# A change to a kernel

A Trainium2 kernel in Tile. Each change is traced through the code before it is run; then its result is given, and at the end why.

## The inputs

From the reference program:

~~~python
D_MODEL = 1024
BATCH = 1
SEQ = 1024
DEPTH = 1
EPS = 1e-6
POOL_WINDOWS = (2, 4, 8, 16)
N_POOL_GROUPS = len(POOL_WINDOWS)
POOL_WIDTH = D_MODEL // 2
POOL_GC = POOL_WIDTH // N_POOL_GROUPS
HEAD_DIM = 64
N_Q_HEADS = (D_MODEL // 2) // HEAD_DIM
N_KV_HEADS = 2
GROUP = N_Q_HEADS // N_KV_HEADS
ATTN_WIDTH = N_Q_HEADS * HEAD_DIM
KV_WIDTH = N_KV_HEADS * HEAD_DIM
WINDOW = 128
BLOCK = 128
NEG_INF = -1e30
ROPE_THETA = 500000.0
ROT_DIM = HEAD_DIM // 4
N_BRANCHES = 2
GATE_WIDTH = N_BRANCHES * D_MODEL
IN_SPLITS = (POOL_WIDTH, POOL_WIDTH + ATTN_WIDTH, POOL_WIDTH + ATTN_WIDTH + KV_WIDTH,
             POOL_WIDTH + ATTN_WIDTH + 2 * KV_WIDTH)
IN_WIDTH = POOL_WIDTH + ATTN_WIDTH + 2 * KV_WIDTH + GATE_WIDTH
D_FF = 4 * D_MODEL
kernel_name = "hybrid_pool_swa_sink_gated_block"
_drawn_inputs = setup_inputs
def setup_inputs(seed: int = 0) -> dict:
    key = jax.random.key(seed)
    ks = jax.random.split(key, 16)
    nrm = jax.random.normal
    f32 = jnp.float32
    def gain(k):
        return 1.0 + 0.1 * nrm(k, (DEPTH, D_MODEL), f32)
    return {
        "x": nrm(ks[0], (BATCH, SEQ, D_MODEL), f32),
        "g_mix_pre": gain(ks[1]),
        "w_in": nrm(ks[2], (DEPTH, D_MODEL, IN_WIDTH), f32) * D_MODEL ** -0.5,
        "b_in": 0.02 * nrm(ks[3], (DEPTH, IN_WIDTH), f32),
        "w_pool": nrm(ks[4], (DEPTH, N_POOL_GROUPS, POOL_GC, POOL_GC), f32) * POOL_GC ** -0.5,
        "pool_scale": 1.0 + 0.1 * nrm(ks[5], (DEPTH, POOL_WIDTH), f32),
        "attn_sinks": 0.5 * nrm(ks[6], (DEPTH, N_Q_HEADS), f32),
        "w_branch_pool": nrm(ks[7], (DEPTH, POOL_WIDTH, D_MODEL), f32) * POOL_WIDTH ** -0.5,
        "w_branch_attn": nrm(ks[8], (DEPTH, ATTN_WIDTH, D_MODEL), f32) * ATTN_WIDTH ** -0.5,
        "w_out": nrm(ks[9], (DEPTH, D_MODEL, D_MODEL), f32) * D_MODEL ** -0.5,
        "g_mix_post": gain(ks[10]),
        "g_mlp_pre": gain(ks[11]),
        "w_up": nrm(ks[12], (DEPTH, D_MODEL, D_FF), f32) * D_MODEL ** -0.5,
        "w_down": nrm(ks[13], (DEPTH, D_FF, D_MODEL), f32) * D_FF ** -0.5,
        "g_mlp_post": gain(ks[14]),
    }
def setup_inputs(seed=0):
    import zlib
    import numpy as np
    out = dict(_drawn_inputs(seed))
    spreads = {}
    factors = {'b_in': 3.3, 'attn_sinks': 8.0}
    for name, (base, spread) in spreads.items():
        noise = np.random.default_rng([zlib.crc32(name.encode()), seed]).standard_normal(out[name].shape)
        drawn = base * np.exp(spread * noise) if base else spread * noise
        out[name] = __import__('jax').numpy.asarray(drawn.astype(out[name].dtype))
    for name, factor in factors.items():
        out[name] = (out[name] * factor).astype(out[name].dtype)
    return out
~~~

## The kernel

This version passes the check below. Parts that the changes do not touch are left out, as marked.

~~~python
import numpy as np
from contextlib import ExitStack, nullcontext
import concourse.bass as bass
import concourse.tile as tile
from concourse import mybir
from concourse._compat import with_exitstack
F32 = mybir.dt.float32
F32R = mybir.dt.float32r
AF = mybir.ActivationFunctionType
ALU = mybir.AluOpType
AX = mybir.AxisListType
P = 128
S = 1024
D = 1024
NT = S // P
NK = D // P
# ... lines 17 to 19 left out
NH = 8
HD = 64
ROT = 16
THETA = 500000.0
F = 4096
NF = F // P
HEAD_ORDER = (0, 4, 1, 5, 2, 6, 3, 7)
# ... lines 27 to 44 stand in the diff
    cp = ctx.enter_context(tc.tile_pool(name="cp", bufs=1))
    bcp = ctx.enter_context(tc.tile_pool(name="bcp", bufs=2))
    st = ctx.enter_context(tc.tile_pool(name="st", bufs=3))
    wp = ctx.enter_context(tc.tile_pool(name="wp", bufs=6))
    sp = ctx.enter_context(tc.tile_pool(name="sp", bufs=3))
    psa_pool = tc.tile_pool(name="psa", bufs=1, space=bass.MemoryType.PSUM)
    psum = {"pool": psa_pool.__enter__(), "bufs": {"sc": 2, "mm": 4}}
    z_dram, y_dram, u_dram, s_dram = (spill[i:j] for i, j in ((0, 16), (16, 20), (20, 24), (24, 28)))
    cnt = [0]
    def nm(s):
        cnt[0] += 1
        return f"{s}_{cnt[0]}"
    def stage(shape):
        return st.tile([P] + shape, F32, tag="st", name=nm("st"))
    def wslot(shape):
        return wp.tile([P] + shape, F32R, tag="wh", name=nm("wh"))
    yp_pool = tc.tile_pool(name="yy", bufs=4, side="right")
    yy = yp_pool.__enter__()
    ga_ = ctx.enter_context(tc.tile_pool(name="ga", bufs=6))
    ap_pool = tc.tile_pool(name="ap", bufs=1)
    ap_ = ap_pool.__enter__()
    def at(tag, bufs, shape, dt=F32):
        return ap_.tile([P] + shape, dt, tag=tag, name=nm(tag), bufs=bufs)
    def bank(tag, shape=None):
        return psum["pool"].tile([P] + (shape or [512]), F32, tag=tag, name=nm(tag), bufs=psum["bufs"][tag])
    def small(n=8, tag="sm"):
        return sp.tile([P, n], F32, tag=tag, name=nm(tag))
    def flat(t):
        return t.rearrange("p a b -> p (a b)")
    def f32(ap):
        return ap.bitcast(F32)
    def split(hi, lo, src, eng=dve, first=None):
        if first is None:
            act.copy(hi, src)
        else:
            first.tensor_copy(hi, src)
        return eng.tensor_tensor(lo, src, f32(hi), ALU.subtract)
    def rsqrt(out_r, sums, n):
        s = small()
        act.activation(s[:, :n], sums, AF.Sqrt, scale=1.0 / D, bias=eps)
        ms = small()
        dve.tensor_scalar(ms[:, :n], sums, 1.0 / D, EPS, ALU.mult, ALU.add)
        r = small()
        dve.reciprocal(r[:, :n], s[:, :n])
        t = small()
        if n == 1:
            dve.scalar_tensor_tensor(t[:, :1], r[:, :1], r[:, :1], ms[:, :1], ALU.mult, ALU.mult)
        else:
            dve.tensor_tensor(t[:, :n], r[:, :n], r[:, :n], ALU.mult)
            dve.tensor_tensor(t[:, :n], t[:, :n], ms[:, :n], ALU.mult)
        dve.tensor_scalar(t[:, :n], t[:, :n], -0.5, 1.5, ALU.mult, ALU.add)
        dve.tensor_tensor(out_r, r[:, :n], t[:, :n], ALU.mult)
# ... lines 97 to 116 left out
    cst = cp.tile([P, C_N], F32, name="cst")
    vec = cp.tile([P, V_N], F32, name="vec")
    snk = cp.tile([P, NH], F32, name="snk")
    nsnk = cp.tile([P, NH], F32, name="nsnk")
    r1 = cp.tile([P, NT], F32, name="r1")
    eps = cp.tile([P, 1], F32, name="eps")
    zeros = nc.const_aps.tensor(0.0, [P, 512], F32).bitcast(F32R)
    ws_first = stage([768])
    nc.scalar.dma_start(ws_first[:, :512], w_qkv[0][:, :512])
    dve.memset(eps, EPS)
    pad = sp.tile([P, 32], F32, name="pad", bufs=1)
    dve.memset(pad, NEG)
    warm = small(1, "warm")
    act.activation(warm, eps, AF.Identity)
    ident = cst[:, C_ID:C_ID + P]
    from_prev = cst[:, C_MASK:C_MASK + P].bitcast(mybir.dt.uint32)
    own_t = cst[:, C_MASK + P:C_MASK + 2 * P]
    neg = pad[:, :1]
    def bcast(src, n):
        t = bcp.tile([P, 1024], F32, tag="bc", name=nm("bc"))
        nc.sync.dma_start(t[:, :n], src.unsqueeze(0).broadcast_to([P, n]))
        return t
    xpool = tc.tile_pool(name="xp", bufs=16, side="right", reuse_waits="tile")
# ... lines 140 to 223 stand in the diff
        a, b = pre[h] = stage([2, 2, 256]), stage([2, 2, 256])
        for t, c in ((a, 0), (b, 2)):
            for i in range(2):
                nc.sync.dma_start(t[:, i].rearrange("p m (k n) -> p m k n", n=P),
                                  w_ba[4 * h + i:4 * h + i + 3:2, :, c:c + 2, :].rearrange("m p k n -> p m k n"))
    def presum(h):
        (a11, a21), (a12, a22) = ([flat(t[:, i]) for i in range(2)] for t in pre[h])
# ... lines 231 to 239 left out
    def presum_store(h):
        a, b = pre.pop(h)
        for j, t in enumerate((b[:, 1], a[:, 0], b[:, 0], a[:, 1])):
            nc.sync.dma_start(s_dram[2 * h:2 * h + 2, :, 256 * j:256 * j + 256].rearrange("m p c -> p m c"), t)
    presum_load(0)
    khi = at("khi", 1, [S], F32R)
# ... lines 246 to 298 stand in the diff
    def wide(ap):
        return ap.unsqueeze(1).unsqueeze(1).broadcast_to([P, 2, 2, P])
    def score_all(n):
        for g in range(2):
            score(n, g)
    def score(n, g):
        qt = qts[n]
        k0 = max(n - 1, 0) * P
        nk = 2 * P if n else P
        if g == 0:
            scores[n] = at("s8", 3, [2, 4, P])
        s4 = scores[n][:, :, 2 * g:2 * g + 2, :]
        sb = bank("sc", [2, 2, 256])
        for i in range(2):
            m = 2 * g + i
            for j, (qx, kx) in enumerate(((0, klo), (1, khi), (0, khi))):
                for kv in range(2):
                    r = slice(kv * HD, (kv + 1) * HD)
                    pe.matmul(sb[:, kv, i, :nk], qt[r, qx, m * P:(m + 1) * P], kx[r, k0:k0 + nk],
                              start=j == 0, stop=j == 2)
        act.copy(s4, sb[:, :, :, nk - P:nk])
        prev[n, g] = s4, sb[:, :, :, :P] if n else wide(neg)
    prev, soft = {}, {}
    def score_prev(n, g):
        s4, other = prev.pop((n, g))
        dve.copy_predicated(s4, wide(from_prev), other)
    def softmax_max(n):
        s8 = scores[n].rearrange("p a b k -> p (a b) k")
# ... lines 327 to 331 left out
    def softmax_exp(n, heads):
        s8, nmx, es, den = soft[n]
# ... lines 334 to 337 left out
    def softmax_scale(n):
        s8, nmx, es, den = soft.pop(n)
# ... lines 340 to 343 left out
    def attend_t(n):
        s8 = scores.pop(n)
        pt = [at("s4", 4, [NH, P], F32R) for _ in range(2)]
        bs = bank("sc", [2, 4, P])
        for kv in range(2):
# ... lines 349 to 352 left out
    def attend_own(n):
        if n:
            pt = probs[n][0]
            pc = [at("s4", 4, [NH, P], F32R) for _ in range(2)]
            for t, s in zip(pc, pt):
                dve.tensor_tensor(t, f32(s), own_t.unsqueeze(1).broadcast_to([P, NH, P]), ALU.mult)
            probs[n] = pt, pc
    WINDOW = ((HD, 0), (3 * HD, 4 * HD))
    def attend_v(n):
        pt, pc = probs.pop(n)
        yt = yy.tile([P, 2, 512], F32, tag="y", name=nm("yt"))
        vp = ((vs[n - 1], pt), (dvs[n], pc)) if n else ((vs[0], pt),)
        yb = bank("sc", [2, 512])
        mms = [(kv, v, p, ph) for v, p in vp for ph in range(2) for kv in range(2)]
        for j, (kv, v, p, ph) in enumerate(mms):
            c = WINDOW[kv][ph]
            pe.matmul(yb[:, kv], v[:, c:c + P], p[ph][:, 4 * kv:4 * kv + 4].rearrange("p i q -> p (i q)"),
                      start=j < 2, stop=j >= len(mms) - 2)
        act.copy(flat(yt), flat(yb))
        for kv in range(2):
            attend_store(nc.sync, n, yt, kv, kv)
        halves[n] = yt
    halves = {}
    def attend_store(q, n, yt, kv, h, **how):
        q.dma_start(y_dram[:, kv * HD:(kv + 1) * HD, n * P:(n + 1) * P].rearrange("m p q -> p m q"),
                    yt[h * HD:(h + 1) * HD, kv, :].rearrange("p (m q) -> p m q", q=P), **how)
    def attend_sum(n):
# ... lines 380 to 390 stand in the diff
        hi, lo = wslot(shape), wslot(shape)
        split(hi, lo, ws)
        return hi, lo
    def mm_fm(bs, whi, wlo, rhs, nk):
        for k in range(nk):
            for th in range(2):
                for hl in range(2):
                    pe.matmul(bs[th], whi[:, k, :], rhs(k, hl, th), start=k == 0 and hl == 0, stop=False)
            for th in range(2):
                pe.matmul(bs[th], wlo[:, k, :], rhs(k, 0, th), start=False, stop=k == nk - 1)
    def xr(k, hl, th):
        return xs_[k][th][:, hl, :]
    OPERAND = {1: "B11", 2: "B21", 3: "B22", 4: "T4", 5: "T1", 6: "T2", 7: "T3"}
    class Pairs:
        def __init__(self, src, big, result, close_first, close0, close1, close_third):
            self.src, self.big, self.result = src, big, result
# ... lines 407 to 411 left out
        def load(self, f, t=None):
            t = stage([NK, P]) if t is None else t
            nc.sync.dma_start(t, self.src[f])
            self.raw[f] = t
        def operand(self, p, i):
            r0, r1_ = self.raw[2 * p], self.raw.get(2 * p + 1)
            if i in (5, 6, 3):
                if p not in self.sums:
                    self.sums[p] = ga_.tile([P, 2, 4, P], F32, tag="ga", name=nm("ws"))
                    dve.tensor_tensor(self.sums[p][:, 0], r1_[:, :4], r1_[:, 4:], ALU.add)
                src, s2 = self.sums[p][:, 0], self.sums[p][:, 1]
                if i == 6:
                    dve.tensor_tensor(s2, src, r0[:, :4], ALU.subtract)
                    src = s2
                elif i == 3:
                    src = r0[:, 4:]
                    dve.tensor_tensor(src, src, s2, ALU.subtract)
            elif i == 7:
                src = r0[:, :4]
                dve.tensor_tensor(src, r0[:, :4], r1_[:, :4], ALU.subtract)
            else:
                src = r0[:, :4] if i == 1 else r0[:, 4:] if i == 2 else r1_[:, 4:]
# ... lines 434 to 436 left out
        def both(self, p, i, j, src, tile_):
            hi, lo = tile_([2, 4, P]), tile_([2, 4, P])
# ... lines 439 to 442 left out
            t = self.sums[p] = ga_.tile([P, 2, 4, P], F32, tag="ga", name=nm("ws"))
# ... lines 444 to 457 left out
        def mm(self, b, p, i, kts=range(4), after=False):
# ... lines 459 to 472 left out
        def start(self, p, b, src=None):
# ... lines 474 to 534 left out
    def ar(shape):
        return ga_.tile([P] + shape, F32R, tag="ga", name=nm("ar"))
    def half(p, i):
        if i == 1:
            gt.f0[p] = ga_.tile([P, S], F32, tag="ga", name=nm("f0"))
# ... lines 540 to 549 left out
        act.copy(f[:, 512:] if i == 1 else f[:, :512], b)
        if i == 2:
            nc.sync.dma_start(f_spill(p), gt.f0.pop(p))
    def load_wb(gi):
        ws = stage([D])
        nc.sync.dma_start(ws, w_bp[gi])
        sc = vec[:, V_PS + gi:V_PS + gi + 1]
        def high():
            wb[gi] = wslot([D]), wslot([D])
            act.activation(wb[gi][0], ws, AF.Identity, scale=sc)
        def low():
            dve.scalar_tensor_tensor(wb[gi][1], ws, sc, f32(wb[gi][0]), ALU.mult, ALU.subtract)
        (lazy if gi > 1 else between[0]).extend((high, low))
    def wb_mm(gi):
        whi, wlo = wb[gi]
        t = ga_.tile([P, D], F32, tag="ga", name=nm("wt"))
        bs = [bank("mm") for _ in range(2)]
        for dj, b in enumerate(bs):
            if dj:
                yield 3 * 0.227
            for j, (ph, w) in enumerate(((0, whi), (1, whi), (0, wlo))):
                pe.matmul(b, wpts[0][:, ph, gi, :], w[:, dj * 512:(dj + 1) * 512], start=j == 0, stop=j == 2)
        for dj, b in enumerate(bs):
            act.copy(t[:, dj * 512:(dj + 1) * 512], b)
        nc.sync.dma_start(wbp_dram[:, :, gi, :].rearrange("m c n -> c m n"), t.rearrange("c (m n) -> c m n", n=P))
        yield 3 * 0.227
    wpts = []
    spilled = (8, 9, 0, 1, 2, 3, 4, 5)
# ... lines 578 to 603 stand in the diff
            if j == 0:
                between[0].append(lambda: gt.operand(*steps[1]))
                between[0].append(lambda: gt.operand(*steps[2]))
            between[0].append(lambda j=j: gt.operand(*steps[j + 3]))
            if i == 1:
                gt.load(2 * steps[j + 4][0])
# ... lines 610 to 612 left out
            yield from half(p, i)
            if j % 4 == 3:
                flush(lazy)
                yield from wb_mm(gi)
    stream = others()
    owed = [0.0]
    def fill(t):
        owed[0] += t
        while owed[0] > 0:
            c = next(stream, None)
            if c is None:
                owed[0] = 0.0
                return
            owed[0] -= c
    chains = {}
    def chain_start(gi):
        f = chains[gi][0]
        act.activation(f, f, AF.Identity, bias=vec[:, V_BU + gi:V_BU + gi + 1])
        chains[gi] = f, 1
    def chain_steps(gis):
        for gi in gis:
            f, step = chains[gi]
            w = WINDOWS[gi]
            if gi % 2 == 0:
                t = g32([S])
# ... lines 638 to 644 stand in the diff
            dve.tensor_copy(t[:, :step], f[:, :step])
            if step == 1:
                chain_u.append((gi, f))
            chains[gi] = t, 2 * step
    chain_u = []
    def chain_neg():
        if chain_u:
            gi, f = chain_u.pop(0)
            act.activation(f, f, AF.Identity, scale=-1.0 * WINDOWS[gi])
            nc.scalar.dma_start(u_dram[gi], f)
    pool_raw = {}
    def pool_diff(gi):
        w, (t, step) = WINDOWS[gi], chains.pop(gi)
        dve.scalar_tensor_tensor(t[:, :w - 1], t[:, :w - 1], 1.0 * w, cst[:, C_CNT:C_CNT + w - 1], ALU.mult, ALU.mult)
        nc.gpsimd.dma_start(t, u_dram[gi], accum_op=ALU.add)
        pool_raw[gi] = t
    def pool_split(gi, tile_):
        hi, lo = ysp[gi] = [flat(tile_([2, 512])) for _ in range(2)]
        t, r = pool_raw.pop(gi), 1.0 / WINDOWS[gi]
        act.activation(hi, t, AF.Identity, scale=r)
        dve.scalar_tensor_tensor(lo, t, r, f32(hi), ALU.mult, ALU.subtract)
    def gate_first(f, b):
        act.copy(f, b)
    def gate_close(m, f):
        gate_finish(m, f)
    def gate_finish(m, f):
        dve.tensor_tensor(f, f, rb, ALU.mult)
# ... lines 672 to 676 left out
        act.activation(f, f, AF.Sigmoid, bias=vec[:, V_BG + m:V_BG + m + 1])
# ... lines 678 to 682 left out
    def gate_result():
        return flat(yy.tile([P, 2, 512], F32, tag="y", name=nm("z")))
# ... lines 685 to 687 left out
    def load_x(kt, place):
        for k in (kt, 4 + kt):
            t = place()
            nc.sync.dma_start(t, xt[k])
            raw_x.setdefault(kt, []).append(t)
    def scale_gate(kt):
        a = raw_x[kt][0]
        act.activation(a, a, AF.Identity, scale=vec[:, V_G + kt:V_G + kt + 1])
    def sum_gate(kt):
        gb = vec[:, V_G + 4 + kt:V_G + 5 + kt]
        a0, a1, b0, b1 = (t[:, th * 512:(th + 1) * 512] for t in raw_x[kt] for th in range(2))
# ... lines 699 to 702 left out
    def split_gate(kt, place):
        for names, src in zip((("T1", "T3"), ("T4", "T2")), raw_x.pop(kt)):
            hi, lo = place(), place()
            split(flat(hi), flat(lo), src)
            for i, n in enumerate(names):
                gt.X[n][kt] = hi[:, i, :], lo[:, i, :]
    for kt in range(4):
        for n, (k, th) in (("B11", (kt, 0)), ("B21", (4 + kt, 0)), ("B22", (4 + kt, 1))):
# ... lines 711 to 744 stand in the diff
        softmax_exp(0, range(3, 8))
        score_prev(1, 0)
# ... lines 747 to 753 stand in the diff
        wpts.append(wpt)
        fill(3.7)
        for n in range(NT):
            attend_t(n)
            attend_own(n)
            if n == 0:
                presum(1)
            flush(due[0])
            if n + 1 < NT:
                early = 1.0 if n > 2 else 0.0
                softmax_exp(n + 1, range(4))
                fill(early)
                softmax_exp(n + 1, range(4, 8))
# ... lines 767 to 772 stand in the diff
                hurry[0] = False
            else:
                fill(4.0)
                split_gate(0, lambda: xp.tile([P, 2, 512], F32R, tag="x", name=nm("T")))
            if n == 6:
                scale_gate(0)
# ... lines 779 to 784 left out
            hurry[0] = n < NT - 3
            fill(1.2 if n < NT - 1 else 0.0)
            hurry[0] = False
            if n + 2 < NT:
                score_all(n + 2)
                if n == 0:
                    presum(1)
                score_prev(n + 2, 0)
                score_prev(n + 2, 1)
            if n == 2:
# ... lines 795 to 804 stand in the diff
            if n + 2 < NT:
                softmax_max(n + 2)
            if n:
                attend_sum(n - 1)
        gt.sums56(8)
        gt.sums37(8)
        fill(1e3)
# ... lines 812 to 816 left out
        attend_sum(NT - 1)
    ap_pool.__exit__(None, None, None)
    psa_pool.__exit__(None, None, None)
    psum["pool"] = ctx.enter_context(tc.tile_pool(name="ps", bufs=4, space=bass.MemoryType.PSUM,
                                                reuse_waits="tile"))
    psum["bufs"] = {"at": 4, "mm": 4}
    gp_pool = tc.tile_pool(name="gp", bufs=17, reuse_waits="tile")
# ... lines 824 to 828 left out
    def g_place():
        return g32([S])
    def load_f0(p):
        f = gt.f0[p] = ga_.tile([P, S], F32, tag="ga", name=nm("f0")) if 1 <= p <= 7 else g32([S])
# ... lines 833 to 835 left out
    def xp_tile(shape):
        return xp.tile([P] + shape, F32R, tag="x", name=nm("wx"))
# ... lines 838 to 840 left out
    with tc.manual_schedule(engines={mybir.EngineType.PE, mybir.EngineType.DVE, mybir.EngineType.Activation,
                                     mybir.EngineType.SP}):
        load_x(1, g_place)
        load_x(2, g_place)
        gt.m1(6, bank("mm"), ga_.tile([P, S], F32, tag="ga", name=nm("f0")))
        gt.split37(8, wslot)
        gt.split56(8, wslot)
        gt.m1(7, bank("mm"), ga_.tile([P, S], F32, tag="ga", name=nm("f0")))
# ... lines 849 to 859 left out
        held = g32([2, 512])
# ... lines 861 to 912 left out
    def attn_lo(name, o):
        hi, lo = attn[name]
# ... lines 915 to 922 left out
        act.activation(flat(t), flat(t), AF.Identity, scale=-1.0)
# ... lines 924 to 928 left out
    def yp_tile(shape):
        return xp.tile([P] + shape, F32R, tag="x", name=nm("yp"))
# ... lines 931 to 936 left out
    with tc.manual_schedule(engines=MANUAL):
# ... lines 938 to 942 left out
        gt.mm(gt.chain[0], 0, 6, after=True)
# ... lines 944 to 949 left out
        gt.mm(gt.chain[0], 0, 7, after=True)
# ... lines 951 to 1024 left out
        hi = wslot([NK, P])
        act.copy(flat(hi), flat(ba_sums[p]))
        ba_sums[p] = ba_sums[p], hi
    def ba_sums_lo(p):
        q, hi = ba_sums.pop(p)
        lo = wslot([NK, P])
        dve.tensor_tensor(flat(lo), flat(q), flat(f32(hi)), ALU.subtract)
        ba_put(p, (5, 6, 3, 7), hi, lo)
    def ba_mm(b, p, i, after=False):
# ... lines 1034 to 1044 left out
        ba_mm(b, p, 2, after=True)
        dve.tensor_tensor(z[:, U], z[:, U], b, ALU.mult)
    def ba_m6(p):
        ba_f[p] = ga_.tile([P, S], F32, tag="ga", name=nm("fv"))
# ... lines 1049 to 1061 left out
        ba_mm(b, p, 4, after=True)
# ... lines 1063 to 1065 left out
        ba_mm(b, p, 3, after=True)
        dve.tensor_tensor(f, f, b, ALU.add)
        dve.tensor_tensor(z[:, V], z[:, V], f, ALU.mult)
    with tc.manual_schedule(engines=MANUAL):
# ... lines 1070 to 1080 left out
        gt.mm(c, 6, 4, after=True)
# ... lines 1082 to 1084 left out
        gt.mm(e, 6, 3, after=True)
# ... lines 1086 to 1100 left out
        gt.mm(b7, 7, 4, after=True)
# ... lines 1102 to 1108 left out
        gt.mm(b5, 7, 3, after=True)
# ... lines 1110 to 1161 left out
        act.activation(dst, src, AF.Identity, scale=-1.0)
# ... lines 1163 to 1166 left out
    def merged(m):
        zp = zm[m]
        first, second = zp[:, :512], zp[:, 512:]
        if m < 4:
            if m % 2 == 0:
                s3raw.append(ga_.tile([P, 2, 512], F32, tag="ga", name=nm("s3")))
# ... lines 1173 to 1180 left out
    def sum4(k):
        first = zm[4 + k][:, :512]
# ... lines 1183 to 1185 left out
    def wo_split(name, c, src, tile_):
        hi, lo = tile_(name + "h"), tile_(name + "l")
# ... lines 1188 to 1199 left out
    def wo_early(name):
        return yy.tile([P, D], F32R, tag="y", name=nm(name))
    def wraw(shape):
        return wp.tile([P] + shape, F32, tag="wh", name=nm("qr"))
# ... lines 1204 to 1214 left out
        for th in range(2):
# ... lines 1216 to 1220 left out
    with tc.manual_schedule(engines=MANUAL):
# ... lines 1222 to 1251 left out
    xqpool = tc.tile_pool(name="xq", bufs=4, side="right", reuse_waits="tile")
    xq = xqpool.__enter__()
    opool = tc.tile_pool(name="wo", bufs=12, side="right", reuse_waits="tile")
# ... lines 1255 to 1258 left out
    junk_b = bcp.tile([P, D], F32, tag="bc", name="junk_b")
# ... lines 1260 to 1273 left out
    def wo_mm(bs, a, w, after=False):
# ... lines 1275 to 1330 left out
        tmp = ga_.tile([P, 2, 512], F32, tag="ga", name=nm("tt"))
# ... lines 1332 to 1334 left out
        act.activation(t3, b12, AF.Identity, scale=g1)
# ... lines 1336 to 1344 left out
    def both_splits(n1, n2, kt, src):
        hi, lo = (yy.tile([P, 2, 512], F32R, tag="y", name=nm(n1)) if kt == 0 else
                  fp.tile([P, 2, 512], F32R, tag="T", name=nm(n1)) for _ in range(2))
# ... lines 1348 to 1355 left out
    def up_close0(m, f):
        act.activation(f[:, 512:], f[:, 512:], AF.Relu)
        act.activation(f, f, AF.Square)
        def store():
# ... lines 1360 to 1363 left out
            s4 = (g32([S]) if m < 2 * NF0 else bcp.tile([P, S], F32, tag="bc", name=nm("s4")))
# ... lines 1365 to 1388 left out
            else:
                q.dma_start(fd[:, 0, :], f[:, :512])
                hi, lo = g[:, :512], f[:, 512:]
# ... lines 1392 to 1394 left out
            def last_part():
                hi, lo = s4[:, :512], s4[:, 512:]
# ... lines 1397 to 1425 left out
    with tc.manual_schedule(engines=MANUAL):
# ... lines 1427 to 1443 left out
        def s12(k):
            hi, lo = gr([D]), gr([D])
# ... lines 1446 to 1482 left out
    with tc.manual_schedule(engines={mybir.EngineType.PE}):
# ... lines 1484 to 1536 left out
    fpool = tc.tile_pool(name="fp", bufs=12, side="right", reuse_waits="tile")
# ... lines 1538 to 1552 left out
        up.m1(p, bank("mm"), bcp.tile([P, S], F32, tag="bc", name=nm("f0")) if p < 6 else None)
# ... lines 1554 to 1556 left out
    with tc.manual_schedule(engines={mybir.EngineType.PE}):
# ... lines 1558 to 1616 left out
    up.rest(0, ga_.tile([P, S], F32, tag="ga", name="f1_first"), b6, b7, bank("at"), done=(6, 7),
            b4=bank("mm"))
    for p in range(1, NP):
        first = p < NF0
# ... lines 1621 to 1670 left out
    rpool = tc.tile_pool(name="rp", bufs=16, side="right", reuse_waits="tile")
    rp = rpool.__enter__()
    dl = ctx.enter_context(tc.tile_pool(name="dl", bufs=16, reuse_waits="tile"))
# ... lines 1674 to 1683 left out
    def held(name, dt=F32):
# ... lines 1685 to 1690 left out
    def later(name, s_):
# ... lines 1692 to 1742 left out
        tt = res["T", s_] = (bcp.tile([P, 4, 256], F32, tag="bc", name=nm("T")) if s_ == NS - 1 else
                             dl.tile([P, 4, 256], F32, tag="x", name=nm("T"), bufs=9))
# ... lines 1745 to 1761 left out
    PARTS = {1: (0, 0, 2, 0), 2: (0, 2, 2, 2), 3: (1, 2, 2, 3), 4: (0, 3, 3, 3), 5: (1, 0, 3, 0), 6: (1, 1, 3, 2),
# ... lines 1763 to 1767 left out
    def quarters_mm(i, s_):
# ... lines 1769 to 1778 left out
        for q in order:
            fs, fk, ws, wk = PARTS[q]
            for t in range(2):
                for j, (fh, wh) in enumerate(PASSES):
                    pe.matmul(part[q][:, t, :], o[fs][fh][:, fk, t * P:(t + 1) * P], o[ws][wh][:, wk, :],
                              start=q not in onto and (s_, t, j) == (0, 0, 0), stop=(s_, t, j) == (NS - 1, 1, 2),
                              skip_group_check=q in onto)
# ... lines 1786 to 1802 left out
    def down_mm(i, s_, bs, after, order, last=(NS - 1, 1)):
# ... lines 1804 to 1810 left out
        squared.append(act.activation(junk, v, AF.Square, scale=ROOT_D, accum_out=sq[:, dj, n:n + 1]))
# ... lines 1812 to 1901 left out
        for name, first, n in LOADS:
# ... lines 1903 to 1938 left out
    def down_step(j, i, s_):
# ... lines 1940 to 1975 left out
        for t in range(4):
            if i == 1:
                act.copy(u[t], bs[t])
            elif i == 2:
                act.copy(c11[t], bs[t])
            elif i == 4:
                n = 4 + t
                late = [(s2, k2, t2) for s2, t2 in LATE_ORDER[t] for k2 in range(2)]
                if t == 3:
                    down_mm(i, s_, bs, False, late[:-2], late[-3])
                    with tc.manual_schedule(engines=CORE):
# ... lines 1987 to 1994 left out
    with tc.manual_schedule(engines={mybir.EngineType.DVE}):
        for j in range(1, AHEAD):
            operands(*steps[j])
        for j, step in enumerate(steps[:-1]):
            down_step(j, *step)
    down_step(len(steps) - 1, *steps[-1])
    rpool.__exit__(None, None, None)
def _layout(inputs):
    a = {k: np.asarray(v) for k, v in inputs.items()}
# ... lines 2004 to 2011 stand in the diff
    x = a["x"][0]
    consts = np.zeros((P, C_N), f)
    consts[:, C_ID:C_ID + P] = np.eye(P, dtype=f)
    consts[:, C_MASK:C_MASK + P] = np.triu(np.ones((P, P), f), 1)
# ... lines 2016 to 2023 stand in the diff
        b_in[:512].reshape(4, P).T,
# ... lines 2025 to 2030 stand in the diff
        ("x", x.reshape(NT, P, D)),
# ... lines 2032 to 2042 stand in the diff
        ("w_bp", a["w_branch_pool"][0].reshape(4, P, D)),
        ("w_ba", fm(a["w_branch_attn"][0].reshape(NH, HD, D)[list(HEAD_ORDER)].reshape(512, D), 8)),
        ("w_o", a["w_out"][0].reshape(NK, P, D)),
        ("w_up", fm(a["w_up"][0], NF)),
        ("w_dn", a["w_down"][0].reshape(NF, P, D)),
    ]
def kernel(**inputs):
# ... lines 2050 to 2053 left out
    for name, arr in _layout(inputs):
        arrays[f"in_{name}_dram"] = np.ascontiguousarray(arr)
        args.append(nc.dram_tensor(f"in_{name}_dram", arr.shape, F32, kind="ExternalInput").ap())
    x1 = nc.dram_tensor("x1_dram", (NT, P, D), F32, kind="Internal").ap()
    spill = nc.dram_tensor("spill_dram", (28, P, S), F32, kind="Internal").ap()
    wbp = nc.dram_tensor("wbp_dram", (8, P, 4, P), F32, kind="Internal").ap()
    fd = nc.dram_tensor("f_dram", (NF // 2, P, 9, 512), F32, kind="Internal").ap()
    out = nc.dram_tensor("out_0_dram", (NT, P, D), F32, kind="ExternalOutput").ap()
    with tile.TileContext(nc) as tc:
        block_kernel(tc, *args, x1, spill, wbp, fd, out)
    r = run_bass_kernel_spmd(nc, [arrays], core_ids=[0])
    return r.results[0]["out_0_dram"].reshape(1, S, D)
~~~

## The check

Each version is built for the chip and then run in the instruction-level simulator with its race detector on. The run must end, and the outputs must be finite and agree with the reference within bounds. A version can fail by a data race, a semaphore race, a deadlock, NaN or inf, wrong values, a read of memory that it has not written, or a refusal by the build. The simulator fills memory that was never written with NaN and refuses most reads of bytes that still belong to an earlier tile. Tile gives a tile its slot at its first write; tiles of one tag take their slots in the order in which the code first writes them, while other ready work may be reordered; a deadlock over slots is found when the kernel is built.

## Change 1, to the kernel above

~~~diff
--- before.py
+++ after.py
@@ -27,18 +27,17 @@
 PASSES = ((0, 0), (0, 1), (1, 0))
 C_ID = 0
 C_MASK = C_ID + P
-C_COS = C_MASK + 2 * P
-C_SIN = C_COS + NT * 8
-C_CNT = C_SIN + NT * 8
+C_CNT = C_MASK + 2 * P
 C_N = C_CNT + 16
 V_G = 0
 V_BU = V_G + 8
 V_BG = V_BU + 4
 V_PS = V_BG + 16
 V_ONE = V_PS + 4
-V_N = V_ONE + 1
+V_BQ = V_ONE + 1
+V_N = V_BQ + 6
 @with_exitstack
-def block_kernel(ctx: ExitStack, tc, xt, x, consts, vecs, sinks, b_qkv, g_post, g_mlp, g_mlp_post,
+def block_kernel(ctx: ExitStack, tc, xt, x, consts, vecs, sinks, rot, g_post, g_mlp, g_mlp_post,
                  w_qkv, w_u, w_g, w_pool, w_bp, w_ba, w_o, w_up, w_dn, x1_dram, spill, wbp_dram, f_dram, out):
     nc = tc.nc
     act, dve, pool, pe = nc.scalar, nc.vector, nc.gpsimd, nc.tensor
@@ -140,84 +139,90 @@
     xp = xpool.__enter__()
     xs_ = []
     wq, wkv = [], []
-    def mm_q(n, k, bq):
-        for j, (xh, h) in enumerate(PASSES):
-            pe.matmul(bq, xs_[k][n // 4][:, xh, n % 4 * P:(n % 4 + 1) * P], wq[k][:, h, :],
-                      start=k == 0 and j == 0, stop=k == NK - 1 and j == 2)
-    def bkv_of(n):
-        return bkv[n // 2 * 2][:, n % 2, :] if n < 4 else bkv[n][:, 0, :]
-    def mm_kv(n, k, joint=False):
-        for j, (xh, h) in enumerate(PASSES):
-            pe.matmul(bkv_of(n), xs_[k][n // 4][:, xh, n % 4 * P:(n % 4 + 1) * P],
-                      wkv[k // 2][:, h, k % 2, :], start=k == 0 and j == 0 and not (joint and n % 2),
-                      stop=k == NK - 1 and j == 2 and not (joint and n % 2 == 0))
-    bq01, bq23 = bank("sc", [2, 512]), bank("sc", [2, 512])
-    bq = {0: bq01[:, 0, :], 1: bq01[:, 1, :], 2: bq23[:, 0, :], 3: bq23[:, 1, :]}
+    def w_in_of(f, k, h):
+        return wq[k][:, h, f * P:(f + 1) * P] if f < 4 else wkv[k // 2][:, h, k % 2, (f - 4) * P:(f - 3) * P]
+    def mm_in(f, th, k, a=0, b=512):
+        for j, (wh, xh) in enumerate(PASSES):
+            pe.matmul(b_in[f, th][:, a:b], w_in_of(f, k, wh), xs_[k][th][:, xh, a:b],
+                      start=k == 0 and j == 0 and a == 0, stop=k == NK - 1 and j == 2)
+    b_in = {}
+    for f in (0, 2):
+        t = bank("sc", [2, 512])
+        b_in[f, 0], b_in[f + 1, 0] = t[:, 0, :], t[:, 1, :]
     bz = bank("mm")
-    bkv = {0: bank("mm", [2, 256]), 2: bank("mm", [2, 256])}
+    for f in (4, 5):
+        b_in[f, 0] = bank("mm")
     for j in range(9):
         pe.matmul(bz, zeros[:, :P], zeros, start=j == 0, stop=j == 8)
-    def scaled(t, xs, gk, th, a, b):
-        src = xs[:, th * 512 + a:th * 512 + b]
-        act.activation(t[:, 0, a:b], src, AF.Identity, scale=gk)
-        dve.scalar_tensor_tensor(t[:, 1, a:b], src, gk, f32(t[:, 0, a:b]), ALU.mult, ALU.subtract)
-    later = []
-    ssq = small()
-    def square_row(n):
-        t = at(*(("qkv", 3) if n % 2 == 0 else ("s4", 4)), [S])
+    def scaled(k, th, xs, a=0, b=512):
+        t, gk = xs_[k][th], vec[:, V_G + k:V_G + k + 1]
+        act.activation(t[:, 0, a:b], xs[:, a:b], AF.Identity, scale=gk)
+        dve.scalar_tensor_tensor(t[:, 1, a:b], xs[:, a:b], gk, f32(t[:, 0, a:b]), ALU.mult, ALU.subtract)
+    ssq = sp.tile([P, NT], F32, name="ssq", bufs=1)
+    def square_row(n, t):
         nc.sync.dma_start(t, x[n])
         act.activation(t, t, AF.Square, accum_out=ssq[:, n:n + 1])
-    for k in range(NK):
-        xs = at("s4", 4, [S])
-        ws = stage([768]) if k else ws_first
-        if k < 2:
+    rb = bcp.tile([P, 1024], F32, tag="bc", name="rb_all")
+    tv = bcp.tile([P, 1024], F32, tag="bc", name="tv")
+    def make_rb(th):
+        c, n = slice(th * 512, (th + 1) * 512), slice(4 * th, 4 * th + 4)
+        rsqrt(r1[:, n], ssq[:, n], 4)
+        row = z_dram[0][0][c]
+        nc.gpsimd.dma_start(row.rearrange("(n p) -> p n", p=P), r1[:, n])
+        nc.gpsimd.dma_start(rb[:, c], row.unsqueeze(0).broadcast_to([P, 512]))
+    with tc.manual_schedule(engines={mybir.EngineType.PE}):
+        for k in range(NK):
+            if k % 2 == 0:
+                xs = at("s4", 4, [S])
+                wkv.append(ga_.tile([P, 2, 2, 256], F32R, tag="ga", name=nm("wkv")))
+            xk = xs[:, k % 2 * 512:(k % 2 + 1) * 512]
+            ws = stage([768]) if k else ws_first
             if k == 0:
                 nc.sync.dma_start(vec, vecs)
-            for a, b in ((0, 256), (256, 512)) if k == 0 else ((0, 512),):
-                nc.sync.dma_start(xs[:, a:b], xt[k][:, a:b])
-            if k:
+                for a, b in ((0, 256), (256, 512)):
+                    nc.sync.dma_start(xk[:, a:b], xt[k][:, a:b])
+                nc.sync.dma_start(ws[:, 512:], w_qkv[k][:, 512:])
+            else:
+                nc.sync.dma_start(xk, xt[k][:, :512])
                 nc.sync.dma_start(ws, w_qkv[k])
+            xs_.append([xp.tile([P, 2, 512], F32R, tag="x", name=nm("x")) for _ in range(2)])
+            q = wslot([2, 512]) if k < 6 else ga_.tile([P, 2, 512], F32R, tag="ga", name=nm("wq"))
+            kv = wkv[-1]
+            wq.append(q)
+            if k == 0:
+                split(q[:, 0, :], q[:, 1, :], ws[:, :512], first=dve)
+                scaled(k, 0, xk, 0, 256)
+                scaled(k, 0, xk, 256, 512)
             else:
-                nc.sync.dma_start(ws[:, 512:], w_qkv[k][:, 512:])
-            later.append((k, xs))
-        else:
-            nc.sync.dma_start(xs, xt[k])
-            nc.sync.dma_start(ws, w_qkv[k])
-            if k == 2:
-                for i, t in later:
-                    nc.sync.dma_start(t[:, 512:], xt[i][:, 512:])
-        halves_ = [xp.tile([P, 2, 512], F32R, tag="x", name=nm("x")) for _ in range(2)]
-        gk = vec[:, V_G + k:V_G + k + 1]
-        q = wslot([2, 512]) if k < 6 else ga_.tile([P, 2, 512], F32R, tag="ga", name=nm("wq"))
-        if k % 2 == 0:
-            wkv.append(ga_.tile([P, 2, 2, 256], F32R, tag="ga", name=nm("wkv")))
-        kv = wkv[-1]
-        first = k == 0
-        if first:
-            split(q[:, 0, :], q[:, 1, :], ws[:, :512], first=dve)
-        for a, b in ((0, 256), (256, 512)) if first else ((0, 512),):
-            scaled(halves_[0], xs, gk, 0, a, b)
-        if not first:
-            split(q[:, 0, :], q[:, 1, :], ws[:, :512])
-        split(kv[:, 0, k % 2, :], kv[:, 1, k % 2, :], ws[:, 512:])
-        if k >= 2:
-            scaled(halves_[1], xs, gk, 1, 0, 512)
-        xs_.append(halves_)
-        wq.append(q)
+                scaled(k, 0, xk)
+                split(q[:, 0, :], q[:, 1, :], ws[:, :512])
+            split(kv[:, 0, k % 2, :], kv[:, 1, k % 2, :], ws[:, 512:])
+            if k == 0:
+                for a in (0, 256):
+                    for f in range(4):
+                        mm_in(f, 0, k, a, a + 256)
+            elif k < 6:
+                for f in range(4):
+                    mm_in(f, 0, k)
+            if k < 6:
+                for f in (4, 5):
+                    mm_in(f, 0, k)
+        for f in (4, 5, 0, 1, 2, 3):
+            for k in (6, 7):
+                mm_in(f, 0, k)
         for n in range(4):
-            mm_q(n, k, bq[n])
-        for n in range(4):
-            mm_kv(n, k, joint=True)
-        if k == 2:
-            for i, t in later:
-                scaled(xs_[i][1], t, vec[:, V_G + i:V_G + i + 1], 1, 0, 512)
-        if k >= 5:
-            square_row(k - 5)
-    for n in range(3, NT):
-        square_row(n)
+            square_row(n, at("qkv", 3, [S]) if n < 3 else at("s4", 4, [S]))
+        make_rb(0)
+        for k in range(NK):
+            if k % 2 == 0:
+                xs = flat(yy.tile([P, 2, 512], F32, tag="y", name=nm("xs")))
+            nc.sync.dma_start(xs[:, k % 2 * 512:(k % 2 + 1) * 512], xt[k][:, 512:])
+            scaled(k, 1, xs[:, k % 2 * 512:(k % 2 + 1) * 512])
+        for n in range(4, NT):
+            square_row(n, at("s8", 3, [2, 4, P]).rearrange("p a b k -> p (a b k)") if n < 7 else at("s4", 4, [S]))
+        make_rb(1)
     nc.sync.dma_start(cst, consts)
     nc.sync.dma_start(snk, sinks.unsqueeze(0).broadcast_to([P, NH]))
-    bq_b = bcast(b_qkv, 768)
     dve.tensor_scalar(nsnk, snk, -1.0, None, ALU.mult)
     pre = {}
     def presum_load(h):
@@ -246,53 +251,68 @@
     klo = at("klo", 1, [S], F32R)
     vs, dvs = {}, {}
     qts = {}
-    tfs = {}
-    def tf_of(n):
-        if n not in tfs:
-            tfs[n] = flat(yy.tile([P, 2, 512], F32, tag="y", name=nm("tf"))) if n in (2, 3, 7) else at("qkv", 3, [1024])
-        return tfs[n]
-    def pre_q(n):
-        dve.scalar_tensor_tensor(tf_of(n)[:, :512], bq[n], r1[:, n:n + 1], bq_b[:, :512], ALU.mult, ALU.add)
-    def pre_kv(n):
-        dve.scalar_tensor_tensor(tf_of(n)[:, 512:768], bkv_of(n), r1[:, n:n + 1], bq_b[:, 512:768], ALU.mult, ALU.add)
-    def rotate(n):
-        tf = tf_of(n)
-        t = tf[:, :768].rearrange("p (h d) -> p h d", d=HD)
-        c = cst[:, C_COS + 8 * n:C_COS + 8 * n + 8].unsqueeze(1).unsqueeze(1).broadcast_to([P, 10, 2, 8])
-        s = cst[:, C_SIN + 8 * n:C_SIN + 8 * n + 8].unsqueeze(1).unsqueeze(1).broadcast_to([P, 10, 2, 8])
-        rot = t[:, :10, :ROT].rearrange("p h (a b) -> p h a b", a=2)
-        a = tf[:, 768:928].rearrange("p (h a b) -> p h a b", a=2, b=8)
-        b = sp.tile([P, 10, 2, 8], F32, tag="rb", name=nm("rb"), bufs=1)
-        eng = pool if n else dve
-        eng.tensor_tensor(a, rot, c, ALU.mult)
-        eng.tensor_tensor(b, rot, s, ALU.mult)
-        eng.tensor_tensor(rot[:, :, 0, :], a[:, :, 0, :], b[:, :, 1, :], ALU.subtract)
-        eng.tensor_tensor(rot[:, :, 1, :], a[:, :, 1, :], b[:, :, 0, :], ALU.add)
-    vfs = {}
+    raw_r, raw_q = {}, {}
+    def raw_in(f, th):
+        if f == 4:
+            raw_r[th] = at("qkv", 3, [2, 512])
+        elif f == 0:
+            raw_q[th] = [yy.tile([P, 2, 512], F32, tag="y", name=nm("q")) if th else at("qkv", 3, [2, 512])]
+        elif f == 2:
+            raw_q[th].append(at("qkv", 3, [2, 512]))
+    def raw_of(f, th):
+        return raw_r[th][:, f - 4, :] if f > 3 else raw_q[th][f // 2][:, f % 2, :]
+    def close_in(f, th):
+        raw_in(f, th)
+        t = raw_of(f, th)
+        dve.tensor_tensor(t, b_in.pop((f, th)), rb[:, th * 512:(th + 1) * 512], ALU.mult)
+        act.activation(t, t, AF.Identity, bias=vec[:, V_BQ + f:V_BQ + f + 1])
+    NR = 80
+    tables, turned, raw_k = {}, {}, {}
+    def load_table(th):
+        tables[th] = at("s4", 4, [2, 512])
+        nc.sync.dma_start(tables[th][:NR], rot[th])
+    def turn(th, eng):
+        t, tab = raw_r[th][:NR], tables.pop(th)
+        turned[th] = [at("s4", 4, [2, 512])[:NR] for _ in range(2)]
+        for i, o in enumerate(turned[th]):
+            eng.tensor_tensor(o, t, tab[:NR, i, :].unsqueeze(1).broadcast_to([NR, 2, 512]), ALU.mult)
+    def turn_end(th, eng):
+        t, (a, b) = raw_r[th][:NR], turned.pop(th)
+        eng.tensor_tensor(t[:, 0], a[:, 0], b[:, 1], ALU.subtract)
+        eng.tensor_tensor(t[:, 1], a[:, 1], b[:, 0], ALU.add)
+    MOVES = ((0, 0, 16, 56), (1, 0, 8, 48), (1, 8, 16, 72))
+    def rows_in(q, th, dst, m):
+        for i, a, b, to in MOVES:
+            q.dma_start(dst[to:to + b - a], raw_r[th][16 * m + a:16 * m + b, i, :])
+    def keys_rest(q, th):
+        t = raw_k[th] = at("s4", 4, [2, 512])[:, 0, :]
+        q.dma_start(t[:48], raw_r[th][NR:, 0, :])
+        q.dma_start(t[NR:], raw_r[th][NR:, 1, :])
+    def values_out(q, th, m):
+        q.dma_start(tv[32 * m:32 * m + 32, th * 512:(th + 1) * 512], raw_of(m, th)[48:80])
+    def split_k(th):
+        c = slice(th * 512, (th + 1) * 512)
+        split(khi[:, c], klo[:, c], raw_k.pop(th))
     def split_v(src, tag, bufs):
         t = at(tag, bufs, [6, HD], F32R)
         pool.memset(f32(t[:, ::5, :]), 0.0)
         split(t[:, 1::3, :], t[:, 2:4, :], src, pool, pool)
         return flat(t)
-    def post_qkv(n):
-        tf = tfs.pop(n)
-        t = tf[:, :768].rearrange("p (h d) -> p h d", d=HD)
-        bt, bk = bank("mm"), bank("mm")
-        for m in range(4):
-            pe.transpose(bt[:, m * P:(m + 1) * P], tf[:, m * P:(m + 1) * P], ident)
-        pe.transpose(bk[:, :P], tf[:, 512:640], ident)
-        qt = at("qt", 2, [2, 512], F32R)
-        split(qt[:, 0, :], qt[:, 1, :], bt)
-        ks = slice(n * P, (n + 1) * P)
-        split(khi[:, ks], klo[:, ks], bk[:, :P])
-        qts[n] = qt
-        vf = at("vf", 3, [2, HD])
-        pool.tensor_copy(vf, t[:, 10:12, :])
-        vfs[n] = vf
+    def split_q(n):
+        qt = qts[n] = at("qt", 2, [2, 512], F32R)
+        for i, src in enumerate(raw_q[n // 4]):
+            hi, lo = (qt[:, h, i * 256:(i + 1) * 256].rearrange("p (m k) -> p m k", k=P) for h in range(2))
+            split(hi, lo, src[:, :, n % 4 * P:(n % 4 + 1) * P])
+    def post_v(n):
+        b = bank("mm")
+        t = tv[:, n * P:(n + 1) * P]
+        pe.transpose(b[:, :P], t, ident)
+        act.copy(t, b[:, :P])
+        vf, old = (tv[:, i * P:(i + 1) * P].rearrange("p (h d) -> p h d", d=HD) for i in (n, max(n - 1, 0)))
         vs[n] = split_v(vf, "v", 4)
         if n:
             dv = at("df", 1, [2, HD])
-            pool.tensor_tensor(dv, vf, vfs.pop(n - 1), ALU.subtract)
+            pool.tensor_tensor(dv, vf, old, ALU.subtract)
             dvs[n] = split_v(dv, "dv", 3)
     scores = {}
     SCALE = HD ** -0.5
@@ -380,11 +400,6 @@
         yt = halves.pop(n)
         for kv in range(2):
             attend_store(nc.gpsimd, n, yt, kv, 1 - kv, accum_op=ALU.add)
-    rb = bcp.tile([P, 1024], F32, tag="bc", name="rb_all")
-    def make_rb():
-        row = z_dram[0][0]
-        nc.sync.dma_start(row.rearrange("(n p) -> p n", p=P), r1)
-        nc.sync.dma_start(rb, row.unsqueeze(0).broadcast_to([P, S]))
     def load_w(src, shape):
         ws = stage(shape)
         nc.sync.dma_start(ws, src)
@@ -578,26 +593,29 @@
     def f_spill(p):
         return u_dram[2 * p - 16] if p > 7 else z_dram[2 * p]
     def others():
-        for n in range(4, NT):
-            bq[n] = bank("mm")
+        for f in (4, 5, 0, 1, 2, 3):
+            b_in[f, 1] = bank("mm")
             for k in range(NK):
-                mm_q(n, k, bq[n])
-                if n == NT - 1 and k == 3:
+                mm_in(f, 1, k)
+                if f == 3 and k == 3:
                     flush(between[0])
                     flush(between[1])
                 if k == NK - 1:
-                    pre_q(n)
+                    close_in(f, 1)
+                    if f == 5:
+                        keys_rest(nc.sync, 1)
+                        turn(1, pool)
+                        turn_end(1, pool)
+                        rows_in(nc.sync, 1, raw_k[1], 4)
+                    elif f < 4:
+                        values_out(nc.sync, 1, f)
+                        rows_in(nc.sync, 1, raw_of(f, 1), f)
+                    if f == 1:
+                        split_k(1)
                 yield 3 * 0.227
-            if n == 5:
+            if f == 2:
                 gt.load(2 * spilled[0])
                 between[0].append(lambda: gt.operand(spilled[0], 1))
-            bkv[n] = bank("mm", [1, 256])
-            for k in range(NK):
-                mm_kv(n, k)
-                if k == NK - 1:
-                    pre_kv(n)
-                    rotate(n)
-                yield 3 * 0.12
         gt.load(2 * spilled[1])
         steps = [(p, i) for p in spilled + (6, 7) for i in (1, 2)]
         for j, (p, i) in enumerate(steps[:16]):
@@ -638,7 +656,7 @@
             elif 2 * step < w:
                 t = ga_.tile([P, S], F32, tag="ga", name=nm("t"))
             elif gi == 1:
-                t = bq_b
+                t = tv
             else:
                 t = gate_result()
             dve.tensor_tensor(t[:, step:], f[:, step:], f[:, :S - step], ALU.add)
@@ -711,34 +729,41 @@
             gt.X[n][kt] = xs_[k][th]
     LOW, HIGH = range(4), range(4, 8)
     with tc.manual_schedule(engines={mybir.EngineType.PE, mybir.EngineType.DVE, mybir.EngineType.Activation}):
-        rsqrt(r1, ssq[:, :NT], NT)
-        make_rb()
+        load_table(0)
+        close_in(4, 0)
+        close_in(5, 0)
+        turn(0, dve)
+        keys_rest(nc.sync, 0)
+        load_table(1)
+        for m in (0, 1):
+            close_in(m, 0)
+            values_out(nc.scalar, 0, m)
+        turn_end(0, dve)
+        rows_in(nc.sync, 0, raw_k[0], 4)
+        for m in (2, 3):
+            close_in(m, 0)
+            values_out(nc.scalar, 0, m)
+        for m in (0, 1):
+            rows_in(nc.sync, 0, raw_of(m, 0), m)
+        for m in (2, 3):
+            rows_in(nc.scalar, 0, raw_of(m, 0), m)
         act.activation(warm, r1[:, :1], AF.Exp)
-        for n in range(4):
-            pre_kv(n)
-        pre_q(0)
-        rotate(0)
-        fill(5.7)
-        pre_q(1)
-        rotate(1)
-        pre_q(2)
-        rotate(2)
-        pre_q(3)
-        rotate(3)
-        post_qkv(0)
-        fill(3.2)
+        fill(5.4)
+        split_k(0)
+        split_q(0)
+        fill(3.4)
         score_all(0)
         presum(0)
         score_prev(0, 0)
         score_prev(0, 1)
         softmax_max(0)
-        fill(1.7)
-        post_qkv(1)
+        post_v(0)
+        split_q(1)
+        fill(2.2)
         presum(0)
         wps = stage([4, P])
         nc.sync.dma_start(wps, w_pool)
         presum_load(1)
-        fill(0.7)
         softmax_exp(0, range(3))
         fill(2.5)
         score_all(1)
@@ -747,7 +772,7 @@
         score_prev(1, 1)
         fill(0.7)
         softmax_scale(0)
-        post_qkv(2)
+        post_v(1)
         softmax_max(1)
         wpt = yy.tile([P, 2, 4, P], F32R, tag="y", name="wpt")
         split(wpt[:, 0], wpt[:, 1], wps)
@@ -767,6 +792,8 @@
                 softmax_scale(n + 1)
                 if n != 2:
                     flush(lazy)
+                if n + 2 < NT:
+                    split_q(n + 2)
                 fill((5.0 if n == 1 else 4.4) - early)
                 hurry[0] = True
                 fill(1.4)
@@ -795,10 +822,11 @@
                 flush(lazy)
             flush(due[1])
             fill({5: 2.0, 6: 2.6, 7: 0.0}.get(n, 0.6))
-            if n + 3 < NT:
-                post_qkv(n + 3)
+            if n + 2 < NT:
+                post_v(n + 2)
             if n == 4:
                 load_x(0, lambda: at("qkv", 3, [S]))
+            if n == 5:
                 gt.load(16, at("qkv", 3, [NK, P]))
             if n == 6:
                 gt.load(17, yy.tile([P, NK, P], F32, tag="y", name="r17"))
@@ -2004,8 +2032,14 @@
     f = np.float32
     c = np.ascontiguousarray
     w_in, b_in = a["w_in"][0], a["b_in"][0]
-    q = w_in[:, 512:1024].reshape(D, NH, HD)[:, HEAD_ORDER, :].reshape(D, 512)
-    bq = b_in[512:1024].reshape(NH, HD)[list(HEAD_ORDER)].reshape(512)
+    def tiles(w):
+        q, k, v = w[:, :512].reshape(-1, NH, HD), w[:, 512:640].reshape(-1, 2, HD), w[:, 640:]
+        ts = [np.concatenate([q[:, m, ROT:], v[:, 32 * m:32 * m + 32], q[:, 4 + m, ROT:]], axis=1) for m in range(4)]
+        h = ROT // 2
+        for g, (i, j) in enumerate(((slice(0, h), slice(h, ROT)), (slice(h, ROT), slice(0, h)))):
+            ts.append(np.concatenate([p for m in range(4) for p in (q[:, m, i], q[:, 4 + m, j])]
+                                     + [k[:, 0, i], k[:, 1, j], k[:, g, ROT:]], axis=1))
+        return np.concatenate(ts, axis=1)
     def fm(w, nm_):
         kk = w.shape[0] // P
         return c(w.reshape(kk, P, nm_, P).transpose(2, 1, 0, 3))
@@ -2016,8 +2050,9 @@
     consts[:, C_MASK + P:C_MASK + 2 * P] = np.triu(np.ones((P, P), f))
     inv = f(THETA) ** (-np.arange(0, ROT, 2, dtype=f) / f(ROT))
     ang = np.arange(S, dtype=f)[:, None] * inv[None, :].astype(f)
-    for col, t in ((C_COS, np.cos(ang)), (C_SIN, np.sin(ang))):
-        consts[:, col:col + NT * 8] = t.reshape(NT, P, 8).transpose(1, 0, 2).reshape(P, NT * 8)
+    cos, sin = (np.tile(t(ang).T, (10, 1)).astype(f) for t in (np.cos, np.sin))
+    sin *= np.where(np.arange(80) // 8 % 2, f(-1.0), f(1.0))[:, None]
+    rot = np.stack([np.stack([t[:, 512 * i:512 * i + 512] for t in (cos, sin)], axis=1) for i in range(2)])
     consts[:, C_CNT:C_CNT + 16] = (f(1.0) / np.arange(1, 17, dtype=f))[None, :]
     vecs = np.concatenate([
         a["g_mix_pre"][0].reshape(8, P).T,
@@ -2025,6 +2060,7 @@
         b_in[1280:].reshape(16, P).T,
         a["pool_scale"][0].reshape(4, P).T,
         np.ones((P, 1), f),
+        tiles(b_in[None, 512:1280]).reshape(6, P).T,
     ], axis=1)
     return [
         ("xt", c(x.T).reshape(NK, P, S)),
@@ -2032,11 +2068,11 @@
         ("consts", consts),
         ("vecs", c(vecs)),
         ("sinks", c(a["attn_sinks"][0])),
-        ("b_qkv", c(np.concatenate([bq, b_in[1024:1280]]))),
+        ("rot", c(rot)),
         ("g_post", a["g_mix_post"][0]),
         ("g_mlp", a["g_mlp_pre"][0]),
         ("g_mlp_post", a["g_mlp_post"][0]),
-        ("w_qkv", c(np.concatenate([q, w_in[:, 1024:1280]], axis=1)).reshape(NK, P, 768)),
+        ("w_qkv", c(tiles(w_in[:, 512:1280])).reshape(NK, P, 768)),
         ("w_u", fm(w_in[:, :512], 4)),
         ("w_g", fm(w_in[:, 1280:], 16)),
         ("w_pool", c(a["w_pool"][0].transpose(2, 0, 1))),
~~~

### Trace

1. Hunks in order.
 - Constants: C_COS/C_SIN go, V_BQ adds 6 vec columns, argument `rot` replaces `b_qkv`.
 - Input phase: projections become feature-major (`mm_in`, banks `b_in`). x is loaded by token half (tag s4, then y). Square rows use qkv, s4 and s8. `make_rb(th)` goes through `z_dram[0][0]`, and `tv` and `rb` share tag bc.
 - Helpers: `close_in`, `turn`, `rows_in`, `keys_rest`, `values_out`, `split_k`, `split_q` and `post_v` replace `pre_q`, `rotate` and `post_qkv`.
 - Old `make_rb` goes. `others()` runs f = 4,5,0,1,2,3. The chain for gi==1 writes `tv`.
 - Prologue and loop: new order, `split_q(n + 2)`, `post_v(n + 2)`, and `gt.load(16)` moves to n==5.
 - Host: `tiles`, the `rot` tables and the bias columns.

2. Host columns. Tile m<4 is head m dims 16:64 (48), v 32m:32m+32 (32), head 4+m dims 16:64 (48), total 128. Tiles 4 and 5 hold 64 query rotary rows, 16 key rotary rows and 48 key rest rows, again 128. The six tiles make 768 columns, as `w_qkv` needs. vecs is 8+4+16+4+1+6 = 39, and V_BQ = 33. The bias passes through the same `tiles`, so it follows the weights.

3. Rotation. Row r of tile 4/5 has frequency r%8, and `np.tile(..., (10, 1))` gives 80 such rows. For head m, x is the first half and y the second; `a0 - b1` and `a1 + b0` are the rotation. For head 4+m the halves are swapped and sin is negated: second·cos + first·sin and first·cos − second·sin. Both are right.

4. Do query and key rows line up? MOVES puts head m dims 8:16 at 48:56 and 0:8 at 56:64; head 4+m dims 8:16 go to 64:72 and 0:8 to 72:80. With m=4 the keys get the same order, while `keys_rest` fills 0:48 and 80:128. Every key row is written before `split_k`, and each dot product pairs equal dims. The v rows 48:80 are overwritten by `rows_in`, but `values_out(m)` precedes it in code for each m, so the overlap is a dependency Tile sees.

5. PSUM groups. For k=0, f=0, a=0, the first matmul has start and clears the whole bank. a=256 has no start, finds clear bits and overwrites, then its second and third passes add. This is the `first_mm` zero-region rule of the Trainium skill (PSUM). Each f owns a 2 KiB bank: `t[:, 0, :]` and `t[:, 1, :]` are separate banks. k=1..5 add; for k=6,7 all six f follow, with stop at k=7 j=2. Banks: sc 2×2 plus mm 4 = 8. mm holds bz, f4 and f5; f=4 th=1 takes the fourth, and f=5 th=1 takes one already finished.

6. rb. `ssq[:, 4th:4th+4]` is filled by four square rows each, r1 goes to DRAM as (n p), and the broadcast read of the same bytes is issued after that write with a dependency on it. The product is psum·rb, then bias by partition. `rsqrt` uses four "sm" tiles in three slots: t takes s's slot after the reciprocal has read it.

7. Tag qkv, 3 slots. raw_r0 and two raw_q0 tiles fill it. raw_r1 (chunk 8) needs raw_r0, whose last readers are the `rows_in` DMAs issued before `fill(5.4)`. raw_q1[1] is written at f=2, k=7, chunk 40, while raw_r1 is still wanted by `rows_in` of f=2,3. Does it block? It needs a raw_q0 tile freed, hence `split_q(3)`, issued in loop n=1 ahead of `fill(5.0)`. Chunk 40 is drawn once the total passes 39·0.681 = 26.56. Fills before it: 5.4+3.4+2.2+2.5+0.7+3.7 = 17.9; n=0 adds 4.4+1.4+1.2+0.6 = 7.6, giving 25.5. So it comes after `split_q(3)`, by a small margin; lines 779-784 are left out and no fill is assumed there.

8. The far end of that stream: f=3 ends at chunk 48, drawn past 32.0. In n=1 the total runs 30.5, 31.9, 33.1, so it is closed before `split_q(4)`, `score_all(4)` and `post_v(4)` in n=2. `split_k(1)` is chunk 32, drawn past 21.1, inside n=0's 4.4 fill.

9. Tag s4, 4 slots. T0, a, b and K0 fill it; T1 follows T0, read by `turn(0)`. In `fill(2.2)` (chunk 16, past 10.2) K1, a1 and b1 take the slots of a, b and K0; `split_k(0)` is ahead of that. In loop 0, pt takes two while K1 holds one. K1 is gone before pt and pc of n=1 need all four. No cycle.

10. Tag y, 4 slots. The four xs tiles are freed by `scaled`. Then wpt, raw_q1[0] (chunk 24, past 15.7, in `fill(3.7)` after wpt), yt(n−1) and yt(n) make exactly four. `attend_sum(n-1)` frees one each trip. r17 at n=6 follows `split_q(7)` of n=5. For qkv, `load_x(0)` at n=4 has raw_q1[1] plus two tiles, and `gt.load(16)` at n=5 comes after `split_q(7)`, which explains its move.

11. tv reuse. Could the gi==1 chain overwrite tv before `post_v(7)` at n=5? The same function's even gi use `g32`, and the gp pool that `g_place` draws on opens after the loop; the call itself is not printed. `post_v` transposes before the in-place copy, and old block n−1 is already token-major. vs has four slots, room for n−1..n+2; dv three suffice. qt has two slots and both are already scored when `split_q(n+2)` writes.

12. Legality. The new compute accesses start at partition 0 (`[:NR]`, 80 rows). Odd partitions 48, 56 and 72 are touched by DMAs only. Pool operands are all SBUF. xp is 16 tiles for 16 slots, ga 4 wkv + 2 wq = 6, wh 6. Space shrinks by the rb and vf tags and cst columns. At f=3, k=3 the flush meets wq[0..3] already used by PE.

13. Weighing: layout, rotation, banks and slots all close on printed lines. The riskiest access is the first write of raw_q1[1], closed by `split_q(n + 2)` standing before `fill(5.0)` at n=1. What remains open is the omitted lines' use of stage and y slots. The forecast is a pass.

Verdict before the run: it passes the check (chance of passing: 80 in 100).

### Result

The version passed the check.

## Why change 1 passed

A near version deadlocked:

~~~text
DeadlockException: Deadlock detected!
Tile v_180_1208 (needed by I-1209, InstMemset from kernel.py::294) is waiting for a slot of tag 'v' of pool 'ap' (bufs=4); all of that tag's slots are held by v_106_723, v_124_888, v_153_1056, v_93_615.
Tile dv_182_1214 (needed by I-1215, InstMemset from kernel.py::294) is waiting for a slot of tag 'dv' of pool 'ap' (bufs=3); all of that tag's slots are held by dv_108_729, dv_126_894, dv_155_1062.
Tile sm_54_396 (needed by I-397, InstReciprocal from kernel.py::87) is waiting for a slot of tag 'sm' of pool 'sp' (bufs=3); all of that tag's slots are held by sm_52_392, sm_53_394, sm_8_112.
[cut]
~~~

From that version to this one (the hunks that bear on the fault; 6 others are left out):

~~~diff
--- before.py
+++ after.py
@@ -159,5 +159,5 @@
         act.activation(t[:, 0, a:b], xs[:, a:b], AF.Identity, scale=gk)
         dve.scalar_tensor_tensor(t[:, 1, a:b], xs[:, a:b], gk, f32(t[:, 0, a:b]), ALU.mult, ALU.subtract)
-    ssq = small()
+    ssq = sp.tile([P, NT], F32, name="ssq", bufs=1)
     def square_row(n, t):
         nc.sync.dma_start(t, x[n])
~~~

The place most easily broken is the slot count of tag `sm` (3 slots) in `rsqrt`, once the row statistics are finished in two halves.

`rsqrt` makes `s`, `ms`, `r`, `t`. Its `dve.reciprocal(r[:, :n], s[:, :n])` needs `s`, `ms` and `r` live together, since `ms` is read later. That already fills three slots.

In the near version `ssq = small()` also sat in tag `sm`. The message fits: sm_54_396, needed by I-397 (InstReciprocal), waits while sm_52_392, sm_53_394 and sm_8_112 hold the slots. Counting the calls of `nm` in the code's order gives 8 for `ssq` and 52, 53 and 54 for `s`, `ms` and `r` of `make_rb(0)`, so the waiting tile is `r` and the holders are `s`, `ms` and `ssq`. `make_rb(0)` cannot free `ssq`, because `square_row` for rows 4 to 7 and `make_rb(1)` still use it. `s` and `ms` wait for the blocked work.

This version's `ssq = sp.tile([P, NT], F32, name="ssq", bufs=1)` takes it out of that tag. `t` then reuses the slot of `s`.

The kernel before the change also had `ssq = small()`, but called `rsqrt` once on all 8 columns. The `ms` instruction was the last read of `ssq`, so `r` could take its slot.

The `v` and `dv` waits look like followers of the stall; the cut message does not show that. The rule comes from the code's tag and bufs, the stated slot rule and the message.

On a chip. No chip run of this version is shown, and a pass in the simulator leaves that open.

The trace in hindsight. The forecast was right. Step 6 came nearest: it counted four `sm` tiles in three slots and the reuse of the slot of `s`. It did not say that `ssq` now lies outside the tag, which is what makes the count work across two `make_rb` calls.

The pass settles the narrow margins of steps 7 and 8 (25.5 against 26.56, then 33.1 against 32.0), and the `stage` and y slots left open in step 13. Step 7 rested on left-out lines, assuming no fill there. Step 11 rested on where `g32` draws its tiles, which is not printed.

To carry over. When a change splits one reduction into several calls of a helper that takes scratch from a shared tag, count the helper's live tiles plus every input of that tag that a later call still needs against its bufs.
